# A change to a kernel

A Trainium2 kernel in Tile. Each change is traced through the code before it is run; then its result is given, and at the end why.

## The inputs

From the reference program:

~~~python
D_MODEL = 1024
BATCH = 1
SEQ = 512
DEPTH = 2
GRID_W = 64
CTX_LEN = 256
D_FF = ((8 * D_MODEL // 3 + 255) // 256) * 256
HALF_STEP = 0.5
N_MOD = 9
RMS_EPS = 1e-6
NEG_INF = -1e30
CONV_CH = D_MODEL // 4
CONV_K = 3
POOL_CH = D_MODEL // 4
POOL_WINDOWS = (2, 4, 8, 16)
POOL_GROUP = POOL_CH // 4
NA_HEAD_DIM = 64
NA_CH = D_MODEL // 2
NA_HEADS = NA_CH // NA_HEAD_DIM
NA_KH_MAX = 8
NA_KW = 16
NA_QC = 16
NA_KB = NA_QC + NA_KW - 1
D_MIX = CONV_CH + POOL_CH + NA_CH
OFF_B = CONV_CH
OFF_C = 2 * CONV_CH
OFF_P = 3 * CONV_CH
OFF_Q = 3 * CONV_CH + POOL_CH
OFF_K = OFF_Q + NA_CH
OFF_V = OFF_K + NA_CH
D_IN = OFF_V + NA_CH
kernel_name = 'hybrid_conv_pool_neighbourhood_macaron_dit'
_drawn_inputs = setup_inputs
def setup_inputs(seed: int = 0) -> dict:
    key = jax.random.key(seed)
    ks = jax.random.split(key, 16)
    f32 = jnp.float32
    nrm = lambda k, shape, s: jax.random.normal(k, shape, f32) * s
    return {
        'x': nrm(ks[0], (BATCH, SEQ, D_MODEL), 1.0),
        'c': nrm(ks[1], (BATCH, D_MODEL), 1.0),
        'ctx': nrm(ks[2], (BATCH, CTX_LEN, D_MODEL), 1.0),
        'c_ctx': nrm(ks[3], (D_MODEL,), 1.0),
        'w_mod': nrm(ks[4], (DEPTH, D_MODEL, N_MOD * D_MODEL), 0.5 * D_MODEL ** -0.5),
        'b_mod': nrm(ks[5], (DEPTH, N_MOD * D_MODEL), 0.01),
        'norm_g': 1.0 + nrm(ks[6], (DEPTH, 3, D_MODEL), 0.02),
        'ffn_w_in': nrm(ks[7], (DEPTH, 2, D_MODEL, 2 * D_FF), D_MODEL ** -0.5),
        'ffn_w_out': nrm(ks[8], (DEPTH, 2, D_FF, D_MODEL), D_FF ** -0.5),
        'w_in': nrm(ks[9], (DEPTH, D_MODEL, D_IN), D_MODEL ** -0.5),
        'conv_w': nrm(ks[10], (DEPTH, CONV_K, CONV_CH), CONV_K ** -0.5),
        'pool_w': nrm(ks[11], (DEPTH, len(POOL_WINDOWS), POOL_GROUP, POOL_GROUP), POOL_GROUP ** -0.5),
        'pool_scale': 1.0 + nrm(ks[12], (DEPTH, POOL_CH), 0.1),
        'rpb': nrm(ks[13], (DEPTH, NA_HEADS, 2 * NA_KH_MAX - 1, 2 * NA_KW - 1), 0.1),
        'w_out': nrm(ks[14], (DEPTH, D_MIX, D_MODEL), D_MIX ** -0.5),
        'final_g': 1.0 + nrm(ks[15], (D_MODEL,), 0.02),
    }
def setup_inputs(seed=0):
    import zlib
    import numpy as np
    out = dict(_drawn_inputs(seed))
    spreads = {}
    factors = {'b_mod': 3.664, 'norm_g': 4.777, 'pool_scale': 10.053, 'rpb': 55.624, 'final_g': 8.216}
    for name, (base, spread) in spreads.items():
        noise = np.random.default_rng([zlib.crc32(name.encode()), seed]).standard_normal(out[name].shape)
        drawn = base * np.exp(spread * noise) if base else spread * noise
        out[name] = __import__('jax').numpy.asarray(drawn.astype(out[name].dtype))
    for name, factor in factors.items():
        out[name] = (out[name] * factor).astype(out[name].dtype)
    return out
~~~

## The kernel

This version passes the check below. Parts that the changes do not touch are left out, as marked.

~~~python
import heapq
import numpy as np
import concourse.bass as bass
from concourse import mybir
F32 = mybir.dt.float32
F32R = mybir.dt.float32r
AF = mybir.ActivationFunctionType
OP = mybir.AluOpType
AX = mybir.AxisListType
PSUM = bass.MemoryType.PSUM
DRAM = bass.MemoryType.DRAM
P = 128
D = 1024
KT = 8
NX = 512
NCTX = 256
T = NX + NCTX
NF = 22
DEPTH = 2
EPS = 1e-6
CHUNKS = [[0, 1]] + [list(range(2 + 4 * i, 6 + 4 * i)) for i in range(5)]
UNIT = 1024
FFN_UNITS = 66
MIX_UNITS = 20
LAYER_UNITS = 2 * FFN_UNITS + MIX_UNITS + 8
MIX_TILES = [None, 8, 12, 4, 0, 9, 13, 2, 6, None, 10, 14, 5, 1, 11, 15, 3, 7]
X, C = (0, 512, 0), (512, 256, 1)
XA, XB = (0, 256, 0), (256, 256, 0)
C_C, C_B, C_G, C_FG, C_CW, C_PS, C_PW = 0, 16, 160, 208, 216, 228, 232
NPAR = 232 + 512
K_ID, K_MASK, K_INV, K_EDGE = 0, 128, 224, 226
NCONST = 226 + 32
def flat(ap):
    return ap.rearrange("p a c -> p (a c)")
class Builder:
    NSTG, NHL, NG, NWM = 3, 6, 6, 3
    def __init__(self, tc, nc, ins, out):
        self.tc, self.nc, self.ins, self.out = tc, nc, ins, out
        self.cnt = 0
        self.t = self.base = 0.0
        self.events = []
        self.busy = False
        self.ready = set()
        self.sqs = {}
        self.sq_rest = None
        self.mod_done = set()
    def nm(self, s):
        self.cnt += 1
        return f"{s}_{self.cnt}"
    def bank(self):
        return self.psum.tile([P, 512], F32, tag="b", name=self.nm("b"))
    def tmp(self):
        return self.work.tile([P, 512], F32, tag="tmp", name=self.nm("tmp"))
    def small(self, n):
        return self.pers.tile([P, n], F32, tag="small", bufs=16, name=self.nm("sm"))
    def mixt(self, shape, tag, bufs, dt=F32):
        return self.mix.tile(shape, dt, tag=tag, bufs=bufs, name=self.nm(tag))
    def defer(self, us, fn, tag=None):
        self.cnt += 1
        heapq.heappush(self.events, (max(self.t, self.base) + us, self.cnt, tag, fn))
    def take(self, e):
        self.busy, busy = True, self.busy
        self.base, base = e[0], self.base
        e[3]()
        self.base, self.busy = base, busy
    def adv(self, cols):
        self.t += cols / 2400.0
        while not self.busy and self.events and self.events[0][0] <= self.t:
            self.take(heapq.heappop(self.events))
    def flush(self, until, *tags):
        while not until():
            e = min(x for x in self.events if x[2] in tags)
            self.events.remove(e)
            heapq.heapify(self.events)
            self.take(e)
    def flush_tag(self, tag, *more):
        self.flush(lambda: all(e[2] != tag for e in self.events), tag, *more)
    def flush_all(self):
        while self.events:
            self.take(heapq.heappop(self.events))
    def init_stream(self):
        order = []
        for l in range(DEPTH):
            b = l * LAYER_UNITS
            order += range(b, b + FFN_UNITS + MIX_UNITS)
            wo = list(range(b + FFN_UNITS + MIX_UNITS, b + FFN_UNITS + MIX_UNITS + 8))
            order += wo + wo
            order += range(b + FFN_UNITS + MIX_UNITS + 8, b + LAYER_UNITS)
        self.order = order
        self.w_dma = self.w_split = self.w_used = self.w_base = 0
        self.stg, self.hl, self.w_low = {}, {}, {}
    def w_load(self, upto):
        while self.w_dma < min(upto, len(self.order)):
            t = self.pers.tile([P, UNIT], F32, tag="stg", bufs=self.NSTG, name=self.nm("stg"))
            self.nc.sync.dma_start(t, self.ins["w"][self.order[self.w_dma]])
            self.stg[self.w_dma] = t
            self.w_dma += 1
    def w_prep(self, upto):
        while self.w_split < min(upto, len(self.order)):
            u = self.w_split
            self.w_load(u + 1)
            t = self.pers.tile([P, 2, 8, P], F32R, tag="hl", bufs=self.NHL, name=self.nm("hl"))
            self.nc.scalar.copy(flat(t[:, 0]), self.stg[u])
            self.hl[u] = self.w_low[u] = t
            self.w_split += 1
            self.defer(1.2, lambda u=u: self.w_rest(u), "low")
    def w_rest(self, u):
        if u in self.w_low:
            t = self.w_low.pop(u)
            self.nc.vector.tensor_tensor(flat(t[:, 1]), self.stg.pop(u), flat(t[:, 0]).bitcast(F32), OP.subtract)
            self.defer(1.0, lambda: self.w_load(u + 1 + self.NSTG), "load")
    def w_next(self, more=False):
        if not more:
            self.w_base = self.w_used
        u = self.w_used
        self.w_prep(max(self.w_base + self.NHL - 1, u + 1))
        for i in sorted(self.w_low):
            if i <= u:
                self.w_rest(i)
        self.w_used += 1
        return self.hl.pop(u)
    def w_free(self):
        self.w_base += 1
        self.w_prep(self.w_base + self.NHL - 1)
    def mm(self, w, b, xs, first, last):
        mm = self.nc.tensor.matmul
        whi, wlo = w[:, 0, b, :], w[:, 1, b, :]
        for o, hi, lo in xs:
            mm(o, whi, hi, start=first, stop=False)
            mm(o, whi, lo, start=False, stop=False)
        for o, hi, lo in xs:
            mm(o, wlo, hi, start=False, stop=last)
        self.adv(3 * sum(x[1].shape[-1] for x in xs))
    def mm3(self, o, a, b, first=True, last=True):
        mm = self.nc.tensor.matmul
        mm(o, a[0], b[0], start=first, stop=False)
        mm(o, a[0], b[1], start=False, stop=False)
        mm(o, a[1], b[0], start=False, stop=last)
        n = 1
        for d in b[0].shape[1:]:
            n *= d
        self.adv(3 * n)
    def transposes(self, ps, srcs):
        for i, a in enumerate(srcs):
            self.nc.tensor.transpose(ps[:, i * P:(i + 1) * P], a, self.ident)
        self.adv(260 * len(srcs))
    def split(self, hi, lo, src, wait=1.0, tag="split", after=None):
        self.nc.scalar.copy(hi, src)
        def low():
            self.nc.vector.tensor_tensor(lo, src, hi.bitcast(F32), OP.subtract)
            if after is not None:
                after()
        self.defer(wait, low, tag)
    def mod_put(self, l, c0, n, v, src):
        nc = self.nc
        dst = self.M[l][:, v, c0:c0 + n]
        b = C_B + l * 72 + c0
        slot = c0 // 8
        nc.vector.tensor_tensor(dst, src, self.par[:, b:b + n], OP.add)
        if slot % 3 == 1:
            g = C_G + (l * 3 + slot // 3) * 8 + c0 % 8
            nc.vector.scalar_tensor_tensor(out=dst, in0=dst, scalar=1.0, in1=self.par[:, g:g + n], op0=OP.add, op1=OP.mult)
        elif slot in (2, 8):
            nc.vector.tensor_scalar(dst, dst, 0.5, None, OP.mult)
        self.mod_done.add((l, c0))
    def mod_add(self, acc, k, src):
        for v in range(2):
            sc = self.sc[:, 2 * k + v: 2 * k + v + 1]
            if k == 0:
                self.nc.vector.tensor_scalar(acc[:, v], src, sc, None, OP.mult)
            else:
                self.nc.vector.scalar_tensor_tensor(out=acc[:, v], in0=src, scalar=sc, in1=acc[:, v], op0=OP.mult, op1=OP.add)
    def mod_fold(self, l, c0, n, acc):
        for v in range(2):
            ps = self.bank()
            self.transposes(ps, [acc[:, v, b * P:(b + 1) * P] for b in range(n)])
            r = self.small(4)[:, :n]
            self.nc.vector.tensor_reduce(r, ps[:, :n * P].rearrange("p (b c) -> p b c", b=n), axis=AX.X, op=OP.add)
            self.mod_put(l, c0, n, v, r)
    def mod_acc(self, n):
        return self.wm_pool.tile([P, 2, n * P], F32, tag="acc", bufs=1, name=self.nm("acc"))
    def mod_chain(self, blocks):
        if not blocks:
            return
        l, cb = blocks[0]
        ts = []
        for kh in range(2):
            t = self.wm_pool.tile([P, 4, 512], F32, tag="wm", bufs=self.NWM, name=self.nm("wm"))
            self.nc.sync.dma_start(t, self.ins["wm"][l, cb, kh])
            ts.append(t)
        acc = []
        def step(k):
            if k == 0:
                acc.append(self.mod_acc(4))
            self.mod_add(acc[0], k, ts[k // 4][:, k % 4, :])
            if k < KT - 1:
                self.defer(self.mod_step, lambda: step(k + 1), "mod")
            else:
                self.defer(3.0, fold, "mod")
        def fold():
            self.mod_fold(l, cb * 4, 4, acc[0])
            self.mod_chain(blocks[1:])
        self.defer(8.0, lambda: step(0), "mod")
    def mcol(self, l, v, slot, k):
        self.flush(lambda: any((l, slot * 8 + k - j) in self.mod_done for j in range(k % 4 + 1)), "mod")
        return self.M[l][:, v, slot * 8 + k: slot * 8 + k + 1]
    def sq_add(self, st, k):
        nc = self.nc
        c0, n, _ = st
        xs = self.x[k][:, c0:c0 + n]
        if k == 0:
            a = self.sqs[st] = self.work.tile([P, 512], F32, tag="sqs", bufs=2, name=self.nm("sqs"))
            nc.scalar.activation(a[:, :n], xs, AF.Square)
            return
        a = self.sqs[st]
        sq = self.tmp()
        nc.scalar.activation(sq[:, :n], xs, AF.Square)
        self.sq_flush()
        self.sq_rest = lambda: nc.vector.tensor_tensor(a[:, :n], a[:, :n], sq[:, :n], OP.add)
    def sq_flush(self):
        if self.sq_rest is not None:
            self.sq_rest()
            self.sq_rest = None
    def rstd(self, st):
        nc = self.nc
        nb = st[1] // P
        self.sq_flush()
        a = self.sqs.pop(st)
        ps = self.bank()
        self.transposes(ps, [a[:, b * P:(b + 1) * P] for b in range(nb)])
        ms, r, t = (self.small(4)[:, :nb] for _ in range(3))
        nc.vector.tensor_reduce(ms, ps[:, :nb * P].rearrange("p (b c) -> p b c", b=nb), axis=AX.X, op=OP.add)
        nc.vector.tensor_scalar(ms, ms, 1.0 / D, EPS, OP.mult, OP.add)
        nc.scalar.activation(t, ms, AF.Sqrt)
        nc.vector.reciprocal(r, t)
        nc.vector.tensor_tensor(t, r, r, OP.mult)
        nc.vector.tensor_tensor(t, t, ms, OP.mult)
        nc.vector.tensor_scalar(t, t, -0.5, 1.5, OP.mult, OP.add)
        nc.vector.tensor_tensor(r, r, t, OP.mult)
        return r
    def spread(self, st, r):
        bc = self.bank()
        self.transposes(bc, [r[:, b:b + 1].broadcast_to([P, P]) for b in range(st[1] // P)])
        return bc
    def norm_tile(self, l, i, st, bc, k):
        nc = self.nc
        c0, n, v = st
        a, sh = self.mcol(l, v, 3 * i + 1, k), self.mcol(l, v, 3 * i, k)
        t, hf = self.tmp()[:, :n], self.tmp()[:, :n]
        hi, lo = self.hhi[k][:, c0:c0 + n], self.hlo[k][:, c0:c0 + n]
        nc.vector.tensor_tensor(t, self.x[k][:, c0:c0 + n], bc[:, :n], OP.mult)
        nc.scalar.activation(hi, t, AF.Identity, bias=sh, scale=a)
        nc.gpsimd.tensor_scalar(hf, t, a, sh, OP.mult, OP.add)
        def rest():
            nc.vector.tensor_tensor(lo, hf, hi.bitcast(F32), OP.subtract)
            self.ready.add((st, k))
        return rest
    def with_rstd(self, st, then, wait):
        tag = ("norm", st)
        def first():
            r = self.rstd(st)
            self.defer(2.3, lambda: then(self.spread(st, r)), tag)
        self.defer(wait, first, tag)
    def norm(self, l, i, st, wait):
        self.ready -= {(st, k) for k in range(KT)}
        tag = ("norm", st)
        def tiles(bc, k, rest):
            more = self.norm_tile(l, i, st, bc, k) if k < KT else None
            if rest is not None:
                rest()
            if k < KT:
                self.defer(1.3 * st[1] / 512 if k else 0.0, lambda: tiles(bc, k + 1, more), tag)
        self.with_rstd(st, lambda bc: tiles(bc, 0, None), wait)
    def h(self, st, k):
        self.flush(lambda: (st, k) in self.ready, ("norm", st))
        c = slice(st[0], st[0] + st[1])
        return self.hhi[k][:, c], self.hlo[k][:, c]
    def gemm_group(self, st, tiles, ks, wof, src):
        ps = {t: self.bank()[:, :st[1]] for t in tiles}
        for ki, k in enumerate(ks):
            hi, lo = src(k)
            for t in tiles:
                w, b = wof(t, k)
                self.mm(w, b, [(ps[t], hi, lo)], ki == 0, ki == len(ks) - 1)
        return ps
    def gemm_last(self, l, slot, streams, ks, wget, src, then, skip=0, free=0):
        for si, st in enumerate(streams):
            for gr in ((0, 1, 2, 3), (4,), (5,), (6,), (7,)) if si == 0 else ((n,) for n in range(8)):
                if si == 0 and gr[0] < skip:
                    continue
                ps = self.gemm_group(st, gr, ks, wget(gr), lambda k: src(st, k))
                for n in gr:
                    self.x_update(l, slot, st, n, ps[n])
                    self.sq_add(st, n)
                if free and si == len(streams) - 1 and gr[-1] % free == free - 1:
                    self.w_free()
            then(st, self.W1 if si == 0 else self.W2)
    def x_update(self, l, slot, st, n, ps):
        c0, w, v = st
        xs = self.x[n][:, c0:c0 + w]
        self.nc.vector.scalar_tensor_tensor(out=xs, in0=ps, scalar=self.mcol(l, v, slot, n), in1=xs, op0=OP.mult, op1=OP.add)
    def gate(self, f, a_ps, b_ps, c0, n):
        nc = self.nc
        s = self.tmp()[:, :n]
# ... lines 305 to 307 left out
        def prod():
            nc.vector.tensor_tensor(s, s, b_ps, OP.mult)
            self.defer(0.7, high, "gate")
        def high():
            nc.scalar.copy(hi, s)
            self.defer(0.7, low, "gate")
        def low():
            nc.vector.tensor_tensor(lo, s, hi.bitcast(F32), OP.subtract)
            self.g_cols[f] += n
        self.defer(0.6, prod, "gate")
    def joined(self, streams):
        return (X, C if C in streams else None)
    def ffn_in(self, f, streams):
        wa, wb = self.w_next(), self.w_next(True)
        _, part = self.joined(streams)
        bx = [self.bank() for _ in range(2)]
        bc = self.bank() if part else None
        for w, wt in enumerate((wa, wb)):
            for k in range(KT):
                xs = [(bx[w], self.hhi[k][:, :512], self.hlo[k][:, :512])]
                if part:
                    xs.append((bc[:, w * 256:(w + 1) * 256], self.hhi[k][:, 512:], self.hlo[k][:, 512:]))
                self.mm(wt, k, xs, k == 0, k == KT - 1)
        self.gate(f, bx[0], bx[1], 0, 512)
        if part:
            self.gate(f, bc[:, :256], bc[:, 256:], 512, 256)
    def ffn_in_first(self, fs, streams):
        ws = {}
        for f in fs:
            for w in (0, 1):
                ws[(f, w)] = self.w_next(len(ws) > 0)
        for st in streams:
            ps = self.gemm_group(st, list(ws), range(KT), lambda t, k: (ws[t], k), lambda k: self.h(st, k))
            for f in fs:
                self.gate(f, ps[(f, 0)], ps[(f, 1)], st[0], st[1])
    def ffn_out(self, l, slot, fs, streams, then=None):
        npu = 8 // len(fs)
        ws = []
        total = sum(s[1] for s in streams)
        def wof(n, f):
            if n // npu == len(ws):
                ws.append(self.w_next(then is not None and len(ws) > 0))
            return ws[n // npu], (n % npu) * len(fs) + fs.index(f)
        def src(st, f):
            self.flush(lambda: self.g_cols[f] == total, "gate")
            c = slice(st[0], st[0] + st[1])
            return self.g[f][:, 0, c], self.g[f][:, 1, c]
        if then is not None:
            self.gemm_last(l, slot, streams, fs, lambda gr: wof, src, then, free=npu)
            return
        full, part = self.joined(streams)
        for n in range(8):
            bx = self.bank()
            if part and n % 2 == 0:
                bc = self.bank()
            for fi, f in enumerate(fs):
                w, b = wof(n, f)
                xs = [(bx, *src(full, f))]
                if part:
                    xs.append((bc[:, n % 2 * 256:n % 2 * 256 + 256], *src(part, f)))
                self.mm(w, b, xs, fi == 0, fi == len(fs) - 1)
            self.x_update(l, slot, full, n, bx)
            if part and n % 2 == 1:
                for m in (n - 1, n):
                    self.x_update(l, slot, part, m, bc[:, m % 2 * 256:m % 2 * 256 + 256])
    def ffn(self, l, s, streams, mods, then, start=None):
        slot = 2 if s == 0 else 8
        self.g, self.g_cols = {}, dict.fromkeys(range(NF), 0)
        name = f"{l}{s}"
        with self.tc.tile_pool(name="wm" + name, bufs=1, reuse_waits="tile") as self.wm_pool, \
                self.tc.tile_pool(name="g" + name, bufs=1, reuse_waits="tile") as self.gpool:
            if start is not None:
                start()
            else:
                self.mod_chain(mods)
            pending = None
            for ci, fs in enumerate(CHUNKS):
                for f in fs:
                    self.g[f] = self.gpool.tile([P, 2, T], F32R, tag="g", bufs=self.NG, name=self.nm("g"))
                if ci == 0:
                    self.ffn_in_first(fs, streams)
                    if start is not None:
                        self.mod_chain(mods)
                else:
                    for i, f in enumerate(fs):
                        self.ffn_in(f, streams)
                        if i == 0:
                            self.ffn_out(l, slot, pending, streams)
                pending = fs
            self.flush_tag("mod")
            self.ffn_out(l, slot, pending, streams, then)
    def project(self, w, streams, step=None):
        pieces = [(st, self.bank()[:, :st[1]]) for st in streams]
        for k in range(KT):
            self.mm(w, k, [(ps, *self.h(st, k)) for st, ps in pieces], k == 0, k == KT - 1)
            if step is not None:
                step(k)
        return pieces
    def values(self, half, w, tiles):
        nc = self.nc
        st = X if tiles[0] < 4 else C
        bs = [self.bank()[:, :256] for _ in tiles]
        for k in range(KT):
            self.h(st, k)
            wt = w[k // 4]
            ws = [flat(wt[:, i])[:, k % 4 * 256:k % 4 * 256 + 256] for i in range(2)]
            for t, o in zip(tiles, bs):
                c = slice(t * P, t * P + P)
                self.mm3(o, (self.hhi[k][:, c], self.hlo[k][:, c]), ws, k == 0, k == KT - 1)
        for b in range(0, len(tiles), 2):
            sb = self.tmp()
            for i in range(2):
                nc.scalar.copy(sb[:, i * 256:(i + 1) * 256], bs[b + i])
            rows = self.vd[tiles[b] * P:(tiles[b] + 2) * P, half * 256:(half + 1) * 256]
            nc.sync.dma_start(rows.rearrange("(t p) n -> p t n", p=P), sb.rearrange("p (t n) -> p t n", t=2))
    def values_load(self, g):
        nc = self.nc
        vf = self.mixt([P, 10, P], "vf", 1)
        cols = slice(g * P, (g + 1) * P)
        rc = self.vd[0:512, cols].rearrange("(r c) n -> r c n", c=64)
        for j in range(4):
            c = (0, 8, 24, 32)[j]
            for rg in range(2):
                nc.sync.dma_start(vf[:, 2 * j + rg, :], rc[4 * rg:4 * rg + 4, c:c + 32, :])
        nc.sync.dma_start(vf[:, 8:10, :], self.vd[512:768, cols].rearrange("(t p) n -> p t n", p=P))
        return vf
    def tables(self, l, g):
        es = []
        src = self.rpbd[l]
        for h in range(2):
            e = self.mixt([P, 512], "E", 2)
            ap = bass.AP(tensor=src.tensor, offset=src.offset + (2 * g + h) * 24 * 1024 + 7 * 64 + 15,
                         ap=[[1024 - 64, 8], [1024 - 1, 16], [1, 496]])
            self.nc.sync.dma_start(e[:, :496], ap)
            es.append(e.rearrange("p (r c) -> p r c", r=8))
        return es
    def qk(self, which, w, streams, dst):
        sc = 0.125 if which == "q" else 1.0
        for st, ps in self.project(w, streams):
            c = slice(st[0], st[0] + st[1])
            hi, lo = dst[0][:, c], dst[1][:, c]
            if which == "q":
                q = self.tmp()[:, :st[1]]
                if st is X:
                    self.nc.scalar.activation(q.rearrange("p (j r c) -> p r j c", j=4, r=8), ps.rearrange("p (r j c) -> p r j c", r=8, j=4),
                                              AF.Copy, scale=sc)
# ... lines 454 to 456 left out
            self.split(hi, lo, ps, tag="qk")
    def attend(self, l, g, kinds, step, vf, E):
        nc = self.nc
        q, k = self.q, self.k
        items = [(kind, h) for kind in kinds for h in range(2)]
        st, pts = {}, {}
        vhl = []
        def load_v():
            vhl.append(self.mixt([P, 2, 10, P], "vhl", 1, F32R))
            self.split(vhl[0][:, 0], vhl[0][:, 1], vf, 1.5, "attend")
        def scores(i):
            kind, h = items[i]
            r = slice(64 * h, 64 * h + 64)
            s = self.bank()
            if kind < 4:
# ... lines 472 to 533 left out
        def apply(j):
# ... lines 535 to 547 left out
            else:
# ... lines 549 to 551 left out
                for h in range(2):
                    r = slice(64 * h, 64 * h + 64)
                    nc.scalar.copy(y[r, 512:768], o[r, h * 256:(h + 1) * 256])
        def begin(i):
            scores(i)
            self.defer(0.7, lambda: soft(i), "attend")
            self.defer(self.L1, lambda: scale(i), "attend")
            self.defer(self.L2, lambda: fold(i), "attend")
        def fold(i):
            flip(i)
            if i % 2 == 1:
                self.defer(self.L3, lambda: apply(i // 2), "attend")
        self.defer(self.LV if g % 2 == 0 else 0.0, load_v, "attend")
        for i in range(len(items)):
            self.defer(0.5 + i * step, lambda i=i: begin(i), "scores")
    def conv_in(self, streams):
        nc = self.nc
        z = self.mixt([P, 772], "z", 2)
        for c in (0, 513, 770):
            nc.vector.memset(z[:, c:c + 1], 0.0)
        for st, ps in self.project(self.w_next(), streams):
            p = 1 if st is X else 514
            nc.scalar.copy(z[:, p:p + st[1]], ps)
        for st, ps in self.project(self.w_next(), streams):
            p = 1 if st is X else 514
            nc.vector.tensor_tensor(z[:, p:p + st[1]], z[:, p:p + st[1]], ps, OP.mult)
        self.z = z
    def conv_out(self, l, j, streams):
        nc = self.nc
        z = self.z
        cw = [self.par[:, C_CW + (l * 2 + j) * 3 + i:C_CW + (l * 2 + j) * 3 + i + 1] for i in range(3)]
        n = 769 if len(streams) == 2 else 512
        u = self.mixt([P, 772], "z", 2)
        nc.vector.tensor_scalar(u[:, 1:1 + n], z[:, 1:1 + n], cw[1], None, OP.mult)
        for i in (0, 2):
            nc.vector.scalar_tensor_tensor(out=u[:, 1:1 + n], in0=z[:, i:i + n], scalar=cw[i], in1=u[:, 1:1 + n], op0=OP.mult, op1=OP.add)
        for st, ps in self.project(self.w_next(), streams):
            p = 1 if st is X else 514
            nc.vector.tensor_tensor(self.y_tile(j)[:, st[0]:st[0] + st[1]], u[:, p:p + st[1]], ps, OP.mult)
    def pool(self, l, j, streams, step=None):
        nc = self.nc
        inv = self.con[:, K_INV + j:K_INV + j + 1]
        edge = self.con[:, K_EDGE + 16 * j:K_EDGE + 16 * j + 16]
        pw = self.par[:, C_PW + (l * 2 + j) * P:C_PW + (l * 2 + j + 1) * P]
        psc = self.par[:, C_PS + l * 2 + j:C_PS + l * 2 + j + 1]
        for st, ps in self.project(self.w_next(), streams, step):
            c0, n, _ = st
            W = n + 24
            a, b = (self.mixt([P, 544], "pl", 2) for _ in range(2))
            v = self.tmp()[:, :n]
            nc.vector.memset(a[:, 0:12], 0.0)
            nc.vector.memset(a[:, 12 + n:W], 0.0)
            nc.scalar.copy(a[:, 12:12 + n], ps)
            nc.scalar.copy(v, ps)
            nc.vector.tensor_tensor(b[:, 1:W], a[:, 0:W - 1], a[:, 1:W], OP.add)
            if j == 0:
                nc.vector.tensor_copy(a[0:64, 12:12 + n], b[0:64, 12:12 + n])
                nc.vector.tensor_tensor(a[64:128, 12:12 + n], b[64:128, 11:11 + n], b[64:128, 13:13 + n], OP.add)
            else:
                nc.vector.tensor_tensor(a[:, 2:W - 1], b[:, 1:W - 2], b[:, 3:W], OP.add)
                nc.vector.tensor_tensor(b[:, 4:W - 3], a[:, 2:W - 5], a[:, 6:W - 1], OP.add)
                nc.vector.tensor_copy(a[0:64, 12:12 + n], b[0:64, 12:12 + n])
                nc.vector.tensor_tensor(a[64:128, 12:12 + n], b[64:128, 8:8 + n], b[64:128, 16:16 + n], OP.add)
            nc.vector.tensor_tensor(a[:, 12:20], a[:, 12:20], edge[:, 0:8], OP.mult)
            nc.vector.tensor_tensor(a[:, 4 + n:12 + n], a[:, 4 + n:12 + n], edge[:, 8:16], OP.mult)
            nc.vector.scalar_tensor_tensor(out=v, in0=a[:, 12:12 + n], scalar=inv, in1=v, op0=OP.mult, op1=OP.subtract)
            def last(c0=c0, n=n, v=v):
                o = self.bank()
                nc.tensor.matmul(o[:, :n], pw, v, start=True, stop=True)
                self.adv(4 * n)
                nc.scalar.activation(self.y_tile(2 + j)[:, c0:c0 + n], o[:, :n], AF.Copy, scale=psc)
            self.defer(6.0, last, "pool")
    def mixing(self, l, want):
        nc = self.nc
        both = len(want) == 2
        step = self.STEP[0 if both else 1]
        kinds = [0, 1, 2, 3, 4] if both else [0, 1, 2, 3]
        cols = T if both else NX
        self.vd = self.dram.tile([T, 512], F32, tag="vd", name=self.nm("vd"))
        qt = lambda n: [self.mixt([P, T], f"{n}{i}", 1, F32R) for i in range(2)]
        vf = {}
        for g in range(4):
            if g == 0:
                wv = [self.w_next(), self.w_next(True)]
                self.values(0, wv, (0, 1, 2, 3))
                E = self.tables(l, 0)
                self.q, self.k = qt("q"), qt("k")
                wq, wk = self.w_next(True), self.w_next(True)
                self.qk("q", wq, [X], self.q)
                self.qk("k", wk, [X], self.k)
                self.values(0, wv, (4, 5))
                vf[0] = self.values_load(0)
                if both:
                    self.qk("q", wq, [C], self.q)
                self.qk("k", wk, [C], self.k)
                self.y = {}
                for i, k in enumerate((4, 0, 5, 6, 2, 7, 1, 3)):
                    self.defer(i * 3.0, lambda k=k: self.park(k, cols), "park")
                self.flush_tag("qk")
            else:
                if g == 2:
                    wv = [self.w_next(), self.w_next(True)]
                    self.values(1, wv, (0, 1, 2, 3))
                    self.values(1, wv, (4, 5))
                w = self.w_next()
                pieces = []
                self.flush_tag("scores", "attend")
                E = self.tables(l, g)
                vf[g] = self.values_load(g)
                q, k = qt("q"), qt("k")
                self.qk("q", w, want, q)
                self.qk("k", self.w_next(), [X, C], k)
                self.flush_tag("qk")
                self.flush_tag("attend")
                self.q, self.k = q, k
            self.attend(l, g, kinds, step, vf[g], E)
            if g % 2 == 0:
                self.conv_in(want)
            else:
                self.conv_out(l, g // 2, want)
                self.pool(l, g // 2, want, self.y_step(cols) if g == 3 else None)
    def park(self, k, cols):
        self.nc.sync.dma_start(self.xd[k, :, :cols], self.x[k][:, :cols])
        self.y[k] = self.xy.tile([P, T], F32, tag="xy", name=self.nm("y"))
    def y_tile(self, k):
        self.flush(lambda: k in self.y, "park")
        return self.y[k]
    def y_split(self, k):
        nc = self.nc
        cols = self.y_cols
        self.split(self.hhi[k][:, :cols], self.hlo[k][:, :cols], self.y[k][:, :cols], 1.0, ("y", k))
        x = self.xy.tile([P, T], F32, tag="xy", name=self.nm("x"))
        self.xs[k] = x
        self.defer(3.0, lambda: nc.sync.dma_start(x[:, :cols], self.xd[k, :, :cols]), "x")
    def y_step(self, cols):
        self.y_cols, self.xs = cols, {}
        def step(k):
            if k in (0, 1, 4, 5, 6):
                self.defer(1.0, lambda: self.y_split(k), ("y", k))
        return step
    def mix_out(self, l, streams, then):
        ws = {}
        def wget(gr):
            for n in gr:
                ws[n] = self.w_next(n > gr[0])
            return lambda n, k: (ws[n], k)
        def y(st, k):
            if k not in self.xs and k in (2, 3, 7):
                if k == 7:
                    self.flush_tag("scores", "attend")
                self.flush_tag("attend" if k == 7 else "pool")
                self.y_split(k)
            self.flush_tag(("y", k))
            c = slice(st[0], st[0] + st[1])
            return self.hhi[k][:, c], self.hlo[k][:, c]
        st = streams[0]
        ps = self.gemm_group(st, (0, 1, 2, 3), [0, 1, 4, 5, 6, 2, 3, 7], wget((0, 1, 2, 3)), lambda k: y(st, k))
        self.flush_tag("x")
        self.x = [self.xs[k] for k in range(KT)]
        for n in range(4):
            self.x_update(l, 5, st, n, ps[n])
            self.sq_add(st, n)
        self.gemm_last(l, 5, streams, range(KT), wget, y, then, skip=4)
    def start(self):
        nc = self.nc
        w = {}
        def load(*idx):
            for i in idx:
                w[i] = self.wm_pool.tile([P, 8, 256], F32, tag="wm", bufs=self.NWM, name=self.nm("wm"))
                nc.sync.dma_start(w[i], self.ins["wm0"][i])
        def tensor(c0, w):
            ps = self.bank()
            for k in range(KT):
                nc.tensor.matmul(ps[:2, :256], self.sc[:, 2 * k: 2 * k + 2], w[:, k, :], start=(k == 0), stop=(k == KT - 1))
            row = self.tmp()
            nc.scalar.copy(row[:2, :256], ps[:2, :256])
            pc = self.bank()
            for b in range(2):
                nc.tensor.transpose(pc[:, 2 * b: 2 * b + 2], row[:2, b * P:(b + 1) * P], self.ident[:2, :2])
            for v in range(2):
                self.mod_put(0, c0, 2, v, pc[:, v:4:2])
        load(0, 1)
        for k in range(KT):
            nc.sync.dma_start(self.x[k][:, :512], self.ins["x"][k, :, :512])
        self.w_load(self.NSTG)
        load(2)
        for k in range(KT):
            self.sq_add(X, k)
        tensor(0, w[0])
        tensor(8, w[1])
        load(3)
        for k in range(KT):
            nc.sync.dma_start(self.x[k][:, 512:], self.ins["x"][k, :, 512:])
        bc = {X: self.spread(X, self.rstd(X))}
        def pre(st, k):
            if st is X:
                self.norm_tile(0, 0, X, bc[X], k)()
                if k % 2 == 1 and k < 7:
                    g = (k + 1) // 2
                    if g < 3:
                        load(2 * g + 2, 2 * g + 3)
                    acc = self.mod_acc(2)
                    for kk in range(KT):
                        self.mod_add(acc, kk, w[2 * g][:, kk, :])
                    tensor(8 + 2 * g, w[2 * g + 1])
                    self.mod_fold(0, 2 * g, 2, acc)
                if k == 4:
                    for kk in range(KT):
                        self.sq_add(C, kk)
                    bc[C] = self.spread(C, self.rstd(C))
            else:
                self.norm_tile(0, 0, C, bc[C], k)()
        for st in (X, C):
            for k in range(KT):
                self.defer(0.0, lambda st=st, k=k: pre(st, k), ("norm", st))
    def build(self):
        tc, nc = self.tc, self.nc
        self.NPB, self.L1, self.L2, self.L3, self.LV = 3, 3.5, 6.0, 4.0, 12.0
        self.W1, self.W2 = 1.5, 8.0
        self.STEP = (4.0, 3.6)
        self.mod_step = 1.5
        with tc.tile_pool(name="psum", bufs=8, space=PSUM, reuse_waits="tile") as self.psum, \
                tc.tile_pool(name="dram", bufs=1, space=DRAM) as self.dram, \
                tc.tile_pool(name="pers", bufs=1) as self.pers, \
                tc.tile_pool(name="xy", bufs=8) as self.xy, \
                tc.tile_pool(name="work", bufs=5, reuse_waits="tile") as self.work, \
                tc.manual_schedule():
            pers = self.pers
            self.par = pers.tile([P, NPAR], F32, name="par")
            self.con = pers.tile([P, NCONST], F32, name="con")
            nc.sync.dma_start(self.par, self.ins["par"])
            nc.sync.dma_start(self.con, self.ins["con"])
            self.ident = self.con[:, K_ID:K_ID + P]
            self.sc = pers.tile([P, 16], F32, name="sc")
            nc.scalar.activation(self.sc, self.par[:, C_C:C_C + 16], AF.Silu)
            self.M = [pers.tile([P, 2, 72], F32, name=f"M{l}") for l in range(DEPTH)]
            self.hhi = [pers.tile([P, T], F32R, name=f"hhi{k}") for k in range(KT)]
            self.hlo = [pers.tile([P, T], F32R, name=f"hlo{k}") for k in range(KT)]
            self.rpbd = [self.dram.tile([8, 24, 1024], F32, name=f"rpbd{l}") for l in range(DEPTH)]
            self.xd = self.dram.tile([KT, P, T], F32, name="xd")
            self.x = [self.xy.tile([P, T], F32, tag="xy", name=self.nm("x")) for _ in range(KT)]
            self.init_stream()
            for l in range(DEPTH):
                first = [(0, cb) for cb in range(4, 18)] if l == 0 else [(1, cb) for cb in range(8, 18)]
                self.ffn(l, 0, [X, C], first, lambda *a: self.norm(l, 1, *a), self.start if l == 0 else None)
                if l == 0:
                    for ll in range(DEPTH):
                        nc.sync.dma_start(self.rpbd[ll], self.ins["rpb"][ll].unsqueeze(1).broadcast_to([8, 24, 1024]))
                post = [X, C] if l == 0 else [XA, XB]
                with tc.tile_pool(name=f"mix{l}", bufs=1, reuse_waits="tile") as self.mix:
                    self.mixing(l, [X, C] if l == 0 else [X])
                    self.mix_out(l, post, lambda *a: self.norm(l, 2, *a))
                second = [(1, cb) for cb in range(8)] if l == 0 else []
                self.ffn(l, 1, post, second, (lambda *a: self.norm(1, 0, *a)) if l == 0 else self.finish)
            self.flush_all()
    def finish(self, st, wait):
        nc = self.nc
        c0, n, _ = st
        def last(bc):
            for k in range(KT):
                o = self.tmp()[:, :n]
                fg = self.par[:, C_FG + k:C_FG + k + 1]
                nc.vector.scalar_tensor_tensor(out=o, in0=self.x[k][:, c0:c0 + n], scalar=fg, in1=bc[:, :n], op0=OP.mult, op1=OP.mult)
                nc.sync.dma_start(self.out[k, :, c0:c0 + n], o)
        self.with_rstd(st, last, wait)
def _weights(ffn_w_in, ffn_w_out, w_in, w_out):
    units = []
    def ffn(l, s):
        a = ffn_w_in[l, s].reshape(KT, P, 2, NF, P).transpose(3, 2, 1, 0, 4).reshape(NF, 2, P, UNIT)
        b = ffn_w_out[l, s].reshape(NF, P, 8, P)
        pend = None
        def outs(fs):
            c = b[fs].transpose(1, 2, 0, 3).reshape(P, -1, UNIT)
            units.extend(c[:, i] for i in range(c.shape[1]))
        for ci, fs in enumerate(CHUNKS):
            for i, f in enumerate(fs):
                units.extend(a[f])
                if i == 0 and pend is not None:
                    outs(pend)
            pend = fs
        outs(pend)
    for l in range(DEPTH):
        ffn(l, 0)
        w = w_in[l].reshape(KT, P, 20, P)
        v = 0
        for t in MIX_TILES:
            if t is None:
                vs = w[:, :, 16 + 2 * v:18 + 2 * v].reshape(2, 4, P, 2 * P).transpose(0, 2, 1, 3).reshape(2, P, UNIT)
                units.extend(vs)
                v += 1
            else:
                units.append(w[:, :, t].transpose(1, 0, 2).reshape(P, UNIT))
        w = w_out[l].reshape(KT, P, 8, P)
        for n in range(8):
            units.append(w[:, :, n].transpose(1, 0, 2).reshape(P, UNIT))
        ffn(l, 1)
    return np.stack(units)
def _columns(a):
    return np.ascontiguousarray(a.reshape(-1, P).T)
def _params(c, c_ctx, b_mod, norm_g, final_g, conv_w, pool_scale, pool_w):
# ... lines 852 to 860 left out
    for l in range(DEPTH):
        for g in range(4):
            r = slice(64 * (g % 2), 64 * (g % 2) + 64)
            pw[r, l * 2 + g // 2, r] = pool_w[l, g]
    par[:, C_PW:C_PW + 512] = pw.reshape(P, 512)
# ... lines 866 to 883 left out
def kernel(x, c, ctx, c_ctx, w_mod, b_mod, norm_g, ffn_w_in, ffn_w_out, w_in, conv_w, pool_w, pool_scale, rpb, w_out, final_g):
# ... lines 885 to 902 left out
    arrays, ins = {}, {}
    for n, a in host.items():
        a = np.ascontiguousarray(a)
        arrays[f"in_{n}_dram"] = a
        ins[n] = nc.dram_tensor(f"in_{n}_dram", a.shape, mybir.dt.from_np(a.dtype), kind="ExternalInput").ap()
    out = nc.dram_tensor("out_0_dram", (KT, P, NX), F32, kind="ExternalOutput").ap()
# ... lines 909 to 913 left out
~~~

## The check

Each version is built for the chip and then run in the instruction-level simulator with its race detector on. The run must end, and the outputs must be finite and agree with the reference within bounds. A version can fail by a data race, a semaphore race, a deadlock, NaN or inf, wrong values, a read of memory that it has not written, or a refusal by the build. The simulator fills memory that was never written with NaN and refuses most reads of bytes that still belong to an earlier tile. Tile gives a tile its slot at its first write; tiles of one tag take their slots in the order in which the code first writes them, while other ready work may be reordered; a deadlock over slots is found when the kernel is built. The race detector takes semaphore waits and drains, with what follows from them, as order. Queue order serves between TensorE's matmuls and transposes, except in the row-tile case below; on another engine it does not order a compute instruction's write after an earlier compute instruction's read, whatever the distance. It also counts as data races, when nothing orders them, two engines on one PSUM bank and 32-partition quadrant, reads included; two matmuls from different row tiles of one tiling mode into one bank and quadrant; and two Pool instructions in which different Q7 cores both read or both write the same 16 partitions, the cores being counted from each operand's start partition. A wait on an engine's compute instruction covers its earlier compute instructions. Most reads of SBUF or PSUM bytes last written under another tensor's name are refused, padding included.

## Change 1, to the kernel above

~~~diff
--- before.py
+++ after.py
@@ -179,28 +179,33 @@
             self.mod_put(l, c0, n, v, r)
     def mod_acc(self, n):
         return self.wm_pool.tile([P, 2, n * P], F32, tag="acc", bufs=1, name=self.nm("acc"))
-    def mod_chain(self, blocks):
+    def mod_load(self, l, cb, kh):
+        t = self.wm_pool.tile([P, 4, 512], F32, tag="wm", bufs=self.NWM, name=self.nm("wm"))
+        self.nc.sync.dma_start(t, self.ins["wm"][l, cb, kh])
+        return t
+    def mod_chain(self, blocks, step=1.5, wait=8.0):
         if not blocks:
             return
-        l, cb = blocks[0]
-        ts = []
-        for kh in range(2):
-            t = self.wm_pool.tile([P, 4, 512], F32, tag="wm", bufs=self.NWM, name=self.nm("wm"))
-            self.nc.sync.dma_start(t, self.ins["wm"][l, cb, kh])
-            ts.append(t)
-        acc = []
-        def step(k):
-            if k == 0:
-                acc.append(self.mod_acc(4))
-            self.mod_add(acc[0], k, ts[k // 4][:, k % 4, :])
-            if k < KT - 1:
-                self.defer(self.mod_step, lambda: step(k + 1), "mod")
-            else:
-                self.defer(3.0, fold, "mod")
-        def fold():
-            self.mod_fold(l, cb * 4, 4, acc[0])
-            self.mod_chain(blocks[1:])
-        self.defer(8.0, lambda: step(0), "mod")
+        nxt = {}
+        def block(i, w):
+            l, cb = blocks[i]
+            acc = self.mod_acc(4)
+            more = i + 1 < len(blocks)
+            def add(k):
+                self.mod_add(acc, k, w[k // 4][:, k % 4, :])
+                if k == 4 and more:
+                    nxt[0] = self.mod_load(*blocks[i + 1], 0)
+            def fold():
+                self.mod_fold(l, cb * 4, 4, acc)
+                if more:
+                    nxt[1] = self.mod_load(*blocks[i + 1], 1)
+                    w2 = dict(nxt)
+                    self.defer(1.0, lambda: block(i + 1, w2), "mod")
+            for k in range(KT):
+                self.defer(k * step, lambda k=k: add(k), "mod")
+            self.defer(KT * step + 3.0, fold, "mod")
+        w = {kh: self.mod_load(*blocks[0], kh) for kh in range(2)}
+        self.defer(wait, lambda: block(0, w), "mod")
     def mcol(self, l, v, slot, k):
         self.flush(lambda: any((l, slot * 8 + k - j) in self.mod_done for j in range(k % 4 + 1)), "mod")
         return self.M[l][:, v, slot * 8 + k: slot * 8 + k + 1]
@@ -386,12 +391,10 @@
                     self.g[f] = self.gpool.tile([P, 2, T], F32R, tag="g", bufs=self.NG, name=self.nm("g"))
                 if ci == 0:
                     self.ffn_in_first(fs, streams)
-                    if start is not None:
-                        self.mod_chain(mods)
                 else:
                     for i, f in enumerate(fs):
                         self.ffn_in(f, streams)
-                        if i == 0:
+                        if i == (1 if start is not None and ci == 1 else 0):
                             self.ffn_out(l, slot, pending, streams)
                 pending = fs
             self.flush_tag("mod")
@@ -419,17 +422,19 @@
             for i in range(2):
                 nc.scalar.copy(sb[:, i * 256:(i + 1) * 256], bs[b + i])
             rows = self.vd[tiles[b] * P:(tiles[b] + 2) * P, half * 256:(half + 1) * 256]
-            nc.sync.dma_start(rows.rearrange("(t p) n -> p t n", p=P), sb.rearrange("p (t n) -> p t n", t=2))
+            nc.scalar.dma_start(rows.rearrange("(t p) n -> p t n", p=P), sb.rearrange("p (t n) -> p t n", t=2))
     def values_load(self, g):
         nc = self.nc
         vf = self.mixt([P, 10, P], "vf", 1)
         cols = slice(g * P, (g + 1) * P)
         rc = self.vd[0:512, cols].rearrange("(r c) n -> r c n", c=64)
-        for j in range(4):
-            c = (0, 8, 24, 32)[j]
-            for rg in range(2):
-                nc.sync.dma_start(vf[:, 2 * j + rg, :], rc[4 * rg:4 * rg + 4, c:c + 32, :])
-        nc.sync.dma_start(vf[:, 8:10, :], self.vd[512:768, cols].rearrange("(t p) n -> p t n", p=P))
+        def load():
+            for j in range(4):
+                c = (0, 8, 24, 32)[j]
+                for rg in range(2):
+                    nc.scalar.dma_start(vf[:, 2 * j + rg, :], rc[4 * rg:4 * rg + 4, c:c + 32, :])
+            nc.scalar.dma_start(vf[:, 8:10, :], self.vd[512:768, cols].rearrange("(t p) n -> p t n", p=P))
+        self.defer(4.0 if g % 2 == 0 else 0.0, load, "attend")
         return vf
     def tables(self, l, g):
         es = []
@@ -594,7 +599,7 @@
         edge = self.con[:, K_EDGE + 16 * j:K_EDGE + 16 * j + 16]
         pw = self.par[:, C_PW + (l * 2 + j) * P:C_PW + (l * 2 + j + 1) * P]
         psc = self.par[:, C_PS + l * 2 + j:C_PS + l * 2 + j + 1]
-        for st, ps in self.project(self.w_next(), streams, step):
+        def begin(st, ps):
             c0, n, _ = st
             W = n + 24
             a, b = (self.mixt([P, 544], "pl", 2) for _ in range(2))
@@ -603,24 +608,32 @@
             nc.vector.memset(a[:, 12 + n:W], 0.0)
             nc.scalar.copy(a[:, 12:12 + n], ps)
             nc.scalar.copy(v, ps)
-            nc.vector.tensor_tensor(b[:, 1:W], a[:, 0:W - 1], a[:, 1:W], OP.add)
-            if j == 0:
-                nc.vector.tensor_copy(a[0:64, 12:12 + n], b[0:64, 12:12 + n])
-                nc.vector.tensor_tensor(a[64:128, 12:12 + n], b[64:128, 11:11 + n], b[64:128, 13:13 + n], OP.add)
-            else:
-                nc.vector.tensor_tensor(a[:, 2:W - 1], b[:, 1:W - 2], b[:, 3:W], OP.add)
-                nc.vector.tensor_tensor(b[:, 4:W - 3], a[:, 2:W - 5], a[:, 6:W - 1], OP.add)
-                nc.vector.tensor_copy(a[0:64, 12:12 + n], b[0:64, 12:12 + n])
-                nc.vector.tensor_tensor(a[64:128, 12:12 + n], b[64:128, 8:8 + n], b[64:128, 16:16 + n], OP.add)
-            nc.vector.tensor_tensor(a[:, 12:20], a[:, 12:20], edge[:, 0:8], OP.mult)
-            nc.vector.tensor_tensor(a[:, 4 + n:12 + n], a[:, 4 + n:12 + n], edge[:, 8:16], OP.mult)
-            nc.vector.scalar_tensor_tensor(out=v, in0=a[:, 12:12 + n], scalar=inv, in1=v, op0=OP.mult, op1=OP.subtract)
-            def last(c0=c0, n=n, v=v):
+            tt, tc = nc.vector.tensor_tensor, nc.vector.tensor_copy
+            lower, upper = slice(0, 64), slice(64, 128)
+            steps = [lambda: tt(b[:, 1:W], a[:, 0:W - 1], a[:, 1:W], OP.add)]
+            d = 1
+            if j == 1:
+                steps += [lambda: tt(a[:, 2:W - 1], b[:, 1:W - 2], b[:, 3:W], OP.add),
+                          lambda: tt(b[:, 4:W - 3], a[:, 2:W - 5], a[:, 6:W - 1], OP.add)]
+                d = 4
+            def ends():
+                tt(a[:, 12:20], a[:, 12:20], edge[:, 0:8], OP.mult)
+                tt(a[:, 4 + n:12 + n], a[:, 4 + n:12 + n], edge[:, 8:16], OP.mult)
+            def less():
+                nc.vector.scalar_tensor_tensor(out=v, in0=a[:, 12:12 + n], scalar=inv, in1=v, op0=OP.mult, op1=OP.subtract)
+            def last():
                 o = self.bank()
                 nc.tensor.matmul(o[:, :n], pw, v, start=True, stop=True)
                 self.adv(4 * n)
                 nc.scalar.activation(self.y_tile(2 + j)[:, c0:c0 + n], o[:, :n], AF.Copy, scale=psc)
-            self.defer(6.0, last, "pool")
+            steps += [lambda: tc(a[lower, 12:12 + n], b[lower, 12:12 + n]),
+                      lambda: tt(a[upper, 12:12 + n], b[upper, 12 - d:12 - d + n], b[upper, 12 + d:12 + d + n], OP.add),
+                      ends, less]
+            for i, f in enumerate(steps):
+                self.defer(1.2 + i * 1.2, f, "pool")
+            self.defer(2.5 + len(steps) * 1.2, last, "pool")
+        for i, (st, ps) in enumerate(self.project(self.w_next(), streams, step)):
+            self.defer(0.3 + 12.0 * i, lambda st=st, ps=ps: begin(st, ps), "pool")
     def mixing(self, l, want):
         nc = self.nc
         both = len(want) == 2
@@ -735,31 +748,37 @@
             nc.sync.dma_start(self.x[k][:, :512], self.ins["x"][k, :, :512])
         self.w_load(self.NSTG)
         load(2)
-        for k in range(KT):
-            self.sq_add(X, k)
         tensor(0, w[0])
         tensor(8, w[1])
         load(3)
         for k in range(KT):
             nc.sync.dma_start(self.x[k][:, 512:], self.ins["x"][k, :, 512:])
+        for k in range(KT):
+            self.sq_add(X, k)
         bc = {X: self.spread(X, self.rstd(X))}
+        rest = [self.norm_tile(0, 0, X, bc[X], k) for k in range(2)]
+        for f in rest:
+            f()
+        load(4)
         def pre(st, k):
-            if st is X:
-                self.norm_tile(0, 0, X, bc[X], k)()
-                if k % 2 == 1 and k < 7:
-                    g = (k + 1) // 2
-                    if g < 3:
-                        load(2 * g + 2, 2 * g + 3)
-                    acc = self.mod_acc(2)
-                    for kk in range(KT):
-                        self.mod_add(acc, kk, w[2 * g][:, kk, :])
-                    tensor(8 + 2 * g, w[2 * g + 1])
-                    self.mod_fold(0, 2 * g, 2, acc)
-                if k == 4:
+            if st is X and k % 2 == 1 and k < 7:
+                g = (k + 1) // 2
+                acc = self.mod_acc(2)
+                for kk in range(KT):
+                    self.mod_add(acc, kk, w[2 * g][:, kk, :])
+                tensor(8 + 2 * g, w[2 * g + 1])
+                load(*((5, 6), (7,), ())[g - 1])
+                self.mod_fold(0, 2 * g, 2, acc)
+                rest = [self.norm_tile(0, 0, X, bc[X], kk) for kk in (k + 1, k + 2)]
+                for f in rest:
+                    f()
+                if k == 5:
+                    self.mod_chain([(0, cb) for cb in range(4, 18)], 1.3, 0.0)
+                if k == 3:
                     for kk in range(KT):
                         self.sq_add(C, kk)
                     bc[C] = self.spread(C, self.rstd(C))
-            else:
+            elif st is C:
                 self.norm_tile(0, 0, C, bc[C], k)()
         for st in (X, C):
             for k in range(KT):
@@ -826,7 +845,7 @@
         for ci, fs in enumerate(CHUNKS):
             for i, f in enumerate(fs):
                 units.extend(a[f])
-                if i == 0 and pend is not None:
+                if i == (1 if l == s == 0 and ci == 1 else 0) and pend is not None:
                     outs(pend)
             pend = fs
         outs(pend)
~~~

### Trace

1. Hunks in order.
 - `mod_chain`: rebuilt around `block`/`add`/`fold`. Tags "wm" (3 slots) and "acc" (1 slot).
 - `ffn`: no chain call after the first chunk. With `start`, chunk 1 places `ffn_out` after its second `ffn_in`.
 - `values`, `values_load`: DMAs move to the ACT queue; the `vf` load is deferred under "attend".
 - `pool`: body cut into deferred steps. Tags "pl" (2), "tmp" (5), PSUM "b" (8).
 - `start`: squares come after two `tensor` calls, tiles are normed in pairs, loads are reordered, and the chain starts in `pre(X, 5)`.
 - `_weights`: unit order for l = s = 0, chunk 1.

2. Do three "wm" slots suffice in the chain? Block i holds w[0] and w[1]. `add(4)` writes nxt[0] into the third slot. At `fold`, `add(0..3)` have read w[0], so nxt[1] gets its slot. Next trip: live are nxt[0] and nxt[1], with old w[1] read by `add(7)` and free. On the last trip, `more` is false and nothing loads. `w2 = dict(nxt)` copies, so a later overwrite of `nxt` does not reach a pending block. All adds are deferred from one base at k*step and `fold` at 8*step+3, so heap order and flush order agree. "acc" is first written in `add(0)` of block i+1, 1.0 after the fold whose transposes read the old one. Closed.

3. Can the chain outlive its pool? `fold` defers the next block within the same call, so `flush_tag("mod")` never sees the tag vanish early. It runs before the final `ffn_out`, inside the pool. For l = 0, s = 0 the blocks are `range(4, 18)`, the same list that `mods` held; the other calls use defaults 1.5 and 8.0.

4. Slots in `start`. `load(0,1)` and `load(2)` fill three. `load(3)` reuses w[0] after `tensor(0, w[0])`; `load(4)` reuses w[1] after `tensor(8, w[1])`. Live: 2, 3, 4.
 - g=1: w[2] is read by `mod_add`, w[3] by `tensor(10)`, then `load(5, 6)`. Live: 4, 5, 6.
 - g=2: 4 and 5 are read, then 7. Live: 6, 7.
 - g=3: both are read, then the chain loads two.
 Every wait of these loads on the sync queue points to instructions issued earlier that need no later DMA. No cycle.

5. Are modulation columns present when norms read them? `tensor(0)` and `tensor(8)` mark (0,0) and (0,8). `mcol` for k=1 scans j=0,1 and finds 8 and 0. g=1 marks 10 and 2 before tiles 2 and 3; g=2 marks 12 and 4 before tiles 4 and 5; g=3 marks 14 and 6 before 6 and 7. k=7 finds 14 at j=1. `bc[C]` is made in `pre(X, 3)`, ahead of any `pre(C, k)`. `h(X, 2)` would flush `pre(X, 0)` and `pre(X, 1)`, giving ready 2 and 3; in practice the first `adv` runs them all, since they are deferred by 0.0.

6. Pairs hold t and hf for two tiles: 4 of 5 "tmp" slots. The last pending square has been emptied by `sq_flush` in `rstd`, and `row` is read before. It fits. PSUM at that point: one gemm bank, bc[X], bc[C], and one or two short-lived ones. Under eight.

7. Weight order. Code: units of f=2, f=3, then two units for pending [0, 1], then f=4. `_weights` runs `units.extend(a[f])` and then `outs(pend)` at i==1 for `l == s == 0 and ci == 1`. Same order. "g": 0 and 1 plus 2..5 make exactly NG = 6, and f=6 is written after that `ffn_out` has read 0 and 1.

8. `vd` and `vf`. The store by `nc.scalar.dma_start` follows `nc.scalar.copy` into `sb`. The Trainium skill's DMA page says two DMAs on one queue are not ordered by it and that the completion semaphore is the order. Here store and load go through the tracked tiles `self.vd` and `vf`, so a wait is generated. ACT is a legal HWDGE issuer, and there is no cast.

9. Is `vf` written before `load_v` reads it? g=0: the load is at T0+4, `load_v` at T1+12 with T1 ≥ T0, both "attend", taken by time. g=1 to 3: `flush_tag("attend")` after the qk flush forces the load before `attend` is called. Is the old `vf` released by then? `flush_tag("scores", "attend")` drains up to the last score (0.5+36, or 0.5+25.2), past `load_v` and its low part (13.5). Closed.

10. `pool` arithmetic. j=0: d=1 gives 11 and 13. j=1: d=4 gives 8 and 16, after both widening steps. W-3 = n+21 covers 16+n. Same operations, per-call `a`, `b`, `v`, and half-partition operands starting in the same quadrant.

11. "pl" has two slots: can `begin(C)` overtake X's steps? `less` for X, j=1, is 8.4 after `begin(X)`, so about T+8.7; `begin(C)` is at T+12.3. Lateness over 3.6 would be needed. The last `adv` of `project` drains all due events, and the next work is `values(1)` (0.32 per call) or the mix_out gemm (0.64), so lateness is about 1. In mix_out `flush_tag("pool")` takes events by time, keeping that order. `last(X)` near T+11.2 to 12.1 leaves one or two `v` tiles, as earlier.

12. C's projection bank is now held for 12.3. Against `values(1, ...)`: 4 banks + 1 + `last`'s one + attend's short ones. Lines of soft, scale, flip and apply are left out; scores come 4.0 apart, so the printed part shows six plus little. The same holds in mix_out: four gemm banks plus one. No count over eight appears.

13. "xy": y[3] takes its slot at `last`, later than before. New x[k] is written 3.0 after `y_split(k)`, whose low part at 1.0 ends y[k], so each new x is matched by a released y. y[2] and y[3] are split only after `flush_tag("pool")`. That flush also keeps every "pl" access inside the mix pool.

14. Weighing: no certain fault found. The riskiest new access is C's delayed read of its projection bank and the reuse of "pl" by `begin(C)`. It is closed by the spacing `0.3 + 12.0 * i` against `1.2 + i * 1.2` over seven steps. Should anything fail, a slot deadlock through hidden attend use of banks or temporaries is likeliest. The forecast is a pass.

Verdict before the run: it passes the check (chance of passing: 82 in 100).

### Result

The version passed the check.

## Why change 1 passed

A near version deadlocked:

~~~text
DeadlockException: Deadlock detected!
Tile stg_1461_6525 (needed by I-6526, InstDMACopy from kernel.py::95) is waiting for a slot of tag 'stg' of pool 'pers' (bufs=3); all of that tag's slots are held by stg_1316_6117, stg_1354_6229, stg_1393_6352.
Tile pl_1434_6479 (needed by I-6510, InstTensorTensor from kernel.py::614) is waiting for a slot of tag 'pl' of pool 'mix0' (bufs=2); all of that tag's slots are held by pl_1433_6478, pl_1442_6485.
If the tiles on a line above must be live at the same time, raise bufs= for their tag or give some of them another tag.
  line 928, in kernel: with tile.TileContext(nc) as tc:
~~~

From that version to this one (the hunks that bear on the fault; one other is left out):

~~~diff
--- before.py
+++ after.py
@@ -600,6 +600,5 @@
         pw = self.par[:, C_PW + (l * 2 + j) * P:C_PW + (l * 2 + j + 1) * P]
         psc = self.par[:, C_PS + l * 2 + j:C_PS + l * 2 + j + 1]
-        wait = 0.0
-        for st, ps in self.project(self.w_next(), streams, step):
+        def begin(st, ps):
             c0, n, _ = st
             W = n + 24
@@ -612,27 +611,28 @@
             tt, tc = nc.vector.tensor_tensor, nc.vector.tensor_copy
             lower, upper = slice(0, 64), slice(64, 128)
-            steps = [lambda a=a, b=b, W=W: tt(b[:, 1:W], a[:, 0:W - 1], a[:, 1:W], OP.add)]
+            steps = [lambda: tt(b[:, 1:W], a[:, 0:W - 1], a[:, 1:W], OP.add)]
             d = 1
             if j == 1:
-                steps += [lambda a=a, b=b, W=W: tt(a[:, 2:W - 1], b[:, 1:W - 2], b[:, 3:W], OP.add),
-                          lambda a=a, b=b, W=W: tt(b[:, 4:W - 3], a[:, 2:W - 5], a[:, 6:W - 1], OP.add)]
+                steps += [lambda: tt(a[:, 2:W - 1], b[:, 1:W - 2], b[:, 3:W], OP.add),
+                          lambda: tt(b[:, 4:W - 3], a[:, 2:W - 5], a[:, 6:W - 1], OP.add)]
                 d = 4
-            def ends(a=a, n=n):
+            def ends():
                 tt(a[:, 12:20], a[:, 12:20], edge[:, 0:8], OP.mult)
                 tt(a[:, 4 + n:12 + n], a[:, 4 + n:12 + n], edge[:, 8:16], OP.mult)
-            def less(a=a, n=n, v=v):
+            def less():
                 nc.vector.scalar_tensor_tensor(out=v, in0=a[:, 12:12 + n], scalar=inv, in1=v, op0=OP.mult, op1=OP.subtract)
-            def last(c0=c0, n=n, v=v):
+            def last():
                 o = self.bank()
                 nc.tensor.matmul(o[:, :n], pw, v, start=True, stop=True)
                 self.adv(4 * n)
                 nc.scalar.activation(self.y_tile(2 + j)[:, c0:c0 + n], o[:, :n], AF.Copy, scale=psc)
-            steps += [lambda a=a, b=b, n=n: tc(a[lower, 12:12 + n], b[lower, 12:12 + n]),
-                      lambda a=a, b=b, n=n, d=d: tt(a[upper, 12:12 + n], b[upper, 12 - d:12 - d + n], b[upper, 12 + d:12 + d + n], OP.add),
+            steps += [lambda: tc(a[lower, 12:12 + n], b[lower, 12:12 + n]),
+                      lambda: tt(a[upper, 12:12 + n], b[upper, 12 - d:12 - d + n], b[upper, 12 + d:12 + d + n], OP.add),
                       ends, less]
             for i, f in enumerate(steps):
-                self.defer(1.0 + wait + i * 1.2, f, "pool")
-            wait += len(steps) * 1.2
-            self.defer(2.5 + wait, last, "pool")
+                self.defer(1.2 + i * 1.2, f, "pool")
+            self.defer(2.5 + len(steps) * 1.2, last, "pool")
+        for i, (st, ps) in enumerate(self.project(self.w_next(), streams, step)):
+            self.defer(0.3 + 12.0 * i, lambda st=st, ps=ps: begin(st, ps), "pool")
     def mixing(self, l, want):
         nc = self.nc
~~~

In `pool`, tag "pl" has two slots, and each stream needs two tiles, `a` and `b`. Tile gives a slot at the first write (the stated builder rule). `a` is written by the memsets, while `b` is first written by the deferred first step.

The near version ran the whole loop over `project(...)` at once and deferred only the steps. In code order both streams' memsets on `a` therefore came before X's first write of `b`. The message fits. `pl_1434` is wanted by an `InstTensorTensor` from line 614, which is the first step's write of `b`, while `pl_1433` and `pl_1442` hold both slots. The name counter makes these X's `b` against X's `a` and C's `a`: 1433 and 1434 are X's pair, `v` and the six `defer` calls of j = 0 take 1435 to 1441, and 1442 is C's `a`. X's `a` cannot be released until steps that come after the write of `b`. The waiting `stg` tile is likely a knock-on.

This version puts allocation, memsets and copies in `begin`, and defers it by `0.3 + 12.0 * i`. Nominally X's `less`, the last reader of X's `a`, is at T + 0.3 + 1.2 + 6 × 1.2 = T + 8.7 for j = 1 and T + 6.3 for j = 0. C's `begin` is at T + 12.3. X's two tiles are thus finished in code order before C's first memset, which leaves 3.6 of margin at j = 1. For j = 1, `flush_tag("pool")` in mix_out takes events by time and keeps that order.

The trace in hindsight. The forecast was right. Step 11 decided it: it asked whether `begin(C)` could overtake X's steps, and its 8.7, 12.3 and 3.6 recount correctly. Its "lateness is about 1" is an estimate, though `values(1)` at 0.32 and the gemm at 0.64 per call recount. It did not spell out the `b`-after-`a` slot order that the near message shows. Step 12 rested on the left-out lines of soft, scale, flip and apply. The pass settles, for this build and simulator run, its open bank count, the "tmp" count and the "xy" reuse of step 13; it settles nothing about the chip. The weight order of step 7 is confirmed by correct values.

To carry over. When a loop body's steps are deferred, list each tag's first writes in the new code order across iterations. A later iteration must not take a slot that an earlier one still needs for a tile not yet written.
